# A change to a kernel

A Trainium2 kernel in Tile for eight cores. Each change is traced through the code before it is run; then its result is given, and at the end why.

## The inputs

From the reference program:

~~~python
D_MODEL = 2048
BATCH = 1
SEQ = 256
DEPTH = 2
GRID_W = 64
CTX_LEN = 256
HEAD_DIM = 128
H_A = 4
WIN_H = 8
WIN_W = 16
H_B = 8
KV_B = 2
H_C = 4
DC = HEAD_DIM // 2
Q_BLOCK = 128
ROPE_THETA = 10000.0
EPS = 1e-6
A_W = H_A * HEAD_DIM
B_QW = H_B * HEAD_DIM
B_KW = KV_B * HEAD_DIM
C_W = H_C * HEAD_DIM
GATE_W = 3 * D_MODEL
SPLITS = (A_W, A_W, A_W, A_W, B_QW, B_KW, B_KW, B_QW, C_W, C_W, C_W, C_W, GATE_W)
N_IN = sum(SPLITS)
kernel_name = "hybrid_natten_gqa_diffattn_prefix_dit"
_drawn_inputs = setup_float32
def setup_float32(seed: int = 0) -> dict:
    key = jax.random.key(0)
    ks = jax.random.split(key, 24)
    f32 = jnp.float32
    sd = D_MODEL ** -0.5
    def nrm(k, shape, s):
        return jax.random.normal(k, shape, f32) * s
    return {
        "x": nrm(ks[0], (BATCH, SEQ, D_MODEL), 1.0),
        "c": nrm(ks[1], (BATCH, D_MODEL), 1.0),
        "ctx": nrm(ks[2], (BATCH, CTX_LEN, D_MODEL), 1.0),
        "c_ctx": nrm(ks[3], (D_MODEL,), 1.0),
        "norm_w": 1.0 + nrm(ks[4], (DEPTH, D_MODEL), 0.02),
        "w_ada": nrm(ks[5], (DEPTH, D_MODEL, 3 * D_MODEL), 0.5 * sd),
        "b_ada": nrm(ks[6], (DEPTH, 3 * D_MODEL), 0.01),
        "w_in": nrm(ks[7], (DEPTH, D_MODEL, N_IN), sd),
        "b_gate": nrm(ks[8], (DEPTH, GATE_W), 0.01),
        "rpb": nrm(ks[9], (DEPTH, H_A, 2 * WIN_H - 1, 2 * WIN_W - 1), 0.02),
        "q_norm_w": 1.0 + nrm(ks[10], (DEPTH, HEAD_DIM), 0.02),
        "k_norm_w": 1.0 + nrm(ks[11], (DEPTH, HEAD_DIM), 0.02),
        "lam_q1": nrm(ks[12], (DEPTH, DC), 0.1),
        "lam_k1": nrm(ks[13], (DEPTH, DC), 0.1),
        "lam_q2": nrm(ks[14], (DEPTH, DC), 0.1),
        "lam_k2": nrm(ks[15], (DEPTH, DC), 0.1),
        "subln_w": 1.0 + nrm(ks[16], (DEPTH, HEAD_DIM), 0.02),
        "w_bo_a": nrm(ks[17], (DEPTH, A_W, D_MODEL), A_W ** -0.5),
        "w_bo_b": nrm(ks[18], (DEPTH, B_QW, D_MODEL), B_QW ** -0.5),
        "w_bo_c": nrm(ks[19], (DEPTH, C_W, D_MODEL), C_W ** -0.5),
        "w_out": nrm(ks[20], (DEPTH, D_MODEL, D_MODEL), sd),
        "final_norm_w": 1.0 + nrm(ks[21], (D_MODEL,), 0.02),
    }
def setup_float32(seed=0):
    import zlib
    import numpy as np
    out = dict(_drawn_inputs(seed))
    spreads = {}
    factors = {'norm_w': 8.0,
     'b_ada': 8.0,
     'b_gate': 8.0,
     'rpb': 8.0,
     'q_norm_w': 8.0,
     'k_norm_w': 8.0,
     'lam_q1': 7.184,
     'lam_k1': 5.605,
     'lam_q2': 6.353,
     'lam_k2': 8.0,
     'subln_w': 8.0,
     'final_norm_w': 2.763}
    for name, (base, spread) in spreads.items():
        noise = np.random.default_rng([zlib.crc32(name.encode()), seed]).standard_normal(out[name].shape)
        drawn = base * np.exp(spread * noise) if base else spread * noise
        out[name] = __import__('jax').numpy.asarray(drawn.astype(out[name].dtype))
    for name, factor in factors.items():
        out[name] = (out[name] * factor).astype(out[name].dtype)
    return out
def setup_inputs():
    return {k: jnp.asarray(v).astype(jnp.bfloat16) for k, v in setup_float32(0).items()}
~~~

## The kernel

This version passes the check below.

~~~python
import math
import numpy as np
import concourse.bass as bass
import concourse.tile as tile
from concourse import mybir
BF = mybir.dt.bfloat16
F16 = mybir.dt.float16
F32 = mybir.dt.float32
I32 = mybir.dt.int32
AF = mybir.ActivationFunctionType
OP = mybir.AluOpType
AX = mybir.AxisListType
GROUP = [list(range(8))]
EPS = 1e-6
ENGINES = [mybir.EngineType.PE, mybir.EngineType.SP, mybir.EngineType.Activation, mybir.EngineType.DVE, mybir.EngineType.Pool]
def input_shard_spec():
    return {}
def _tables():
    pos = np.arange(256)
    row, col = (pos // 64).astype(np.float32), (pos % 64).astype(np.float32)
    def angles(rot):
        n = rot // 4
        inv = (10000.0 ** (-np.arange(n, dtype=np.float32) / n)).astype(np.float32)
        return np.concatenate([row[:, None] * inv, col[:, None] * inv], -1)
    ab, ac = angles(128), angles(64)
    cos_b = np.concatenate([np.cos(ab)] * 2, -1)
    sin_b = np.concatenate([-np.sin(ab), np.sin(ab)], -1)
    cos_c = np.concatenate([np.cos(ac)] * 4, -1)
    sin_c = np.concatenate([-np.sin(ac), np.sin(ac)] * 2, -1)
    t = np.zeros((8, 128, 4, 2, 128), np.float32)
    s = np.zeros((8, 128, 8), np.float32)
    m = np.zeros((8, 128, 256), np.float32)
    c = np.arange(64)
    st = np.clip(c - 8, 0, 48)
    inwin = (c[None] >= st[:, None]) & (c[None] < st[:, None] + 16)
    wmask = np.where(inwin, 0.0, -1e30).astype(np.float32)
    wmask = np.tile(wmask, (2, 4))
    for p in range(8):
        is_c = p >= 4
        tabs = [cos_c if is_c else np.ones_like(cos_c), sin_c if is_c else np.zeros_like(sin_c), cos_b, sin_b]
        for i, a in enumerate(tabs):
            t[p, :, i] = a.reshape(2, 128, 128).transpose(1, 0, 2)
        lo = np.arange(128) < 64
        if is_c:
            s[p, :, 0] = np.where(lo, 64 ** -0.5, 0)
            s[p, :, 1] = np.where(lo, 0, 64 ** -0.5)
        else:
            s[p, :, 0] = 128 ** -0.5
            s[p, :, 1] = 128 ** -0.5
            m[p] = wmask
        s[p, :, 2] = 1.0 if is_c else 0.0
        s[p, :, 3] = 0.0 if is_c else 1.0
    return t.reshape(8, 128, 1024), s, m
def kernel(tc, ins, outs):
    from contextlib import ExitStack
    with ExitStack() as es:
        es.enter_context(tc.manual_schedule(engines=set(ENGINES)))
        _body(tc, ins, outs, es)
def _body(tc, ins, outs, es):
    import ml_dtypes
    nc = tc.nc
    out = outs[0]
    V, S, G, T, SP = nc.vector, nc.scalar, nc.gpsimd, nc.tensor, nc.sync
    pid = SP.partition_id()
    grp = SP.snap(pid // 4)
    hd = SP.snap(pid % 4)
    tabs_np, sc_np, mask_np = _tables()
    d_tab = nc.inline_tensor(tabs_np, name="c_tab")
    d_sc = nc.inline_tensor(sc_np, name="c_sc")
    d_mask = nc.inline_tensor(mask_np.astype(ml_dtypes.bfloat16), name="c_mask")
    cp = es.enter_context(tc.sbuf_pool(name="cp", bufs=1))
    wp = es.enter_context(tc.sbuf_pool(name="wp", bufs=1))
    ap_ = es.enter_context(tc.sbuf_pool(name="act", bufs=1))
    tp = es.enter_context(tc.sbuf_pool(name="tmp", bufs=2))
    pacc = es.enter_context(tc.psum_pool(name="pacc", bufs=4))
    ptr = es.enter_context(tc.psum_pool(name="ptr", bufs=2))
    psc = es.enter_context(tc.psum_pool(name="psc", bufs=2))
    def acc(n=512):
        return pacc.tile([128, n], F32, tag="acc", name="acc")
    def ptile(dt=F32, n=512):
        return ptr.tile([128, n], dt, tag="tr", name="tr")
    def after(inst, dep, why):
        tc.add_manual_dep(inst.ins, dep.ins.name, mybir.DependencyInfo(
            mybir.DependencyClass.Sync, mybir.DependencyReason.DATA), reason=why)
    chain = []
    IN_FLIGHT = 3.4
    def wdma(dst, src, paced=True, dep=None):
        n = 1
        for d in src.shape:
            n *= d
        cost = max(0.36, n * 2 / 333e3 * (2 if src.shape[-1] < 256 else 1))
        i = SP.dma_start(out=dst, in_=src)
        if dep is not None:
            after(i, dep, "order")
        if paced:
            tot = 0.0
            for prev, c in reversed(chain):
                if tot >= IN_FLIGHT:
                    after(i, prev, "pace")
                    break
                tot += c
        chain.append((i, cost))
        return i
    w_in, w_ada = ins["w_in"], ins["w_ada"]
    ident_t = cp.tile([128, 128], F32, name="ident")
    ident = ident_t[:]
    V.memset(ident, 1.0)
    ones_f = cp.tile([128, 128], F32, name="ones_f")
    V.memset(ones_f[:], 1.0)
    G.affine_select(out=ident, in_=ident, pattern=[[1, 128]], compare_op=OP.is_equal, fill=0.0, base=0, channel_multiplier=-1)
    warm = cp.tile([128, 1], F32, name="warm")
    rows0 = cp.tile([32, 128], BF, name="rows0")
    SP.dma_start(out=rows0[0:16, :], in_=ins["c"].rearrange("o (k p) -> (o k) p", p=128))
    SP.dma_start(out=rows0[16:32, :], in_=ins["c_ctx"].rearrange("(k p) -> k p", p=128))
    S.activation(warm[:], ones_f[:, 0:1], AF.Tanh)
    ada_w = {}
    def load_ada(l, parts, paced, first=False):
        src = w_ada[l].rearrange("(k p) n -> p k n", p=128)
        for j in parts:
            for h in range(2):
                t = (wp.tile([128, 8, 256], BF, name="ada", tag="wg%d_%d" % (j, h)) if first
                     else ap_.tile([128, 8, 256], BF, name="ada", tag="adas%d" % h))
                wdma(t[:], src[:, 8 * h:8 * h + 8, bass.ds(pid * 256 + 2048 * j, 256)], paced)
                ada_w[l, j, h] = t
    xT = ap_.tile([128, 2, 512], F32, name="xT")
    xown = ap_.tile([128, 4, 256], BF, name="xown", tag="qT0_1")
    for t in range(4):
        srcd = (ins["ctx"] if t < 2 else ins["x"])[0, (t % 2) * 128:(t % 2) * 128 + 128, bass.ds(pid * 256, 256)]
        wdma(xown[:, t, :], srcd, False)
    load_ada(0, (1,), False, first=True)
    rows1 = cp.tile([14, 256], BF, name="rows1")
    own_s = bass.ds(pid * 256, 256)
    SP.dma_start(out=rows1[0:6, :], in_=ins["b_ada"].rearrange("l (j n) -> (l j) n", j=3)[:, own_s])
    SP.dma_start(out=rows1[6:12, :], in_=ins["b_gate"].rearrange("l (j n) -> (l j) n", j=3)[:, own_s])
    SP.dma_start(out=rows1[12:14, :], in_=ins["norm_w"][:, own_s])
    rows2 = cp.tile([2, 128], BF, name="rows2")
    SP.dma_start(out=rows2[:], in_=ins["subln_w"][:, :])
    load_ada(0, (0,), True, first=True)
    identb = cp.tile([128, 128], BF, name="identb")
    identh = cp.tile([128, 128], F16, name="identh")
    V.tensor_copy(identb[:], ident)
    V.tensor_copy(identh[:], ident)
    ones_b = cp.tile([128, 1], BF, name="ones_b")
    V.memset(ones_b[:], 1.0)
    def rsqrt(dst, v, n, between=None):
        yi = tp.tile([128, n], I32, tag="rsq_i%d" % n, name="yi")
        y = tp.tile([128, n], F32, tag="rsq_y%d" % n, name="y")
        t = tp.tile([128, n], F32, tag="rsq_t%d" % n, name="t")
        V.tensor_scalar(yi[:], v.bitcast(I32), 1, None, op0=OP.logical_shift_right)
        V.tensor_scalar(y[:].bitcast(I32), yi[:], -1.0, float(0x5F1FFFF9), op0=OP.mult, op1=OP.add)
        c0 = 0.703952253
        for it, (a, b) in enumerate(((-c0, c0 * 2.38924456), (-0.5, 1.5))):
            V.tensor_tensor(t[:], y[:], y[:], op=OP.mult)
            if between:
                between()
            V.scalar_tensor_tensor(t[:], t[:], a, v, op0=OP.mult, op1=OP.mult)
            if between:
                between()
            V.scalar_tensor_tensor(dst if it else y[:], t[:], b, y[:], op0=OP.add, op1=OP.mult)
    def allgather(dst, src, *, pattern="R p f -> S p R f"):
        with tc.collective(replica_groups=GROUP, shared_outs=[dst], sems=1) as cc:
            (recv,) = cc.sems
            inc = cc.remote_dma_broadcast_einops(dst, src, remote_sem=recv, repeat=pattern)
            cc.wait_inc(recv, inc, acquire=[dst])
    def interleave(filler, steps, ratio=1):
        for _ in steps:
            for _ in range(ratio):
                next(filler, None)
    def drain_gen(g):
        for _ in g:
            pass
    p0 = ptile(BF, 64)
    T.transpose(p0[:, 0:32], rows0[:], identb[0:32, 0:32])
    vec0 = cp.tile([128, 32], F32, name="vec0")
    V.tensor_copy(vec0[:], p0[:, 0:32])
    csilu = cp.tile([128, 32], F32, name="csilu")
    cth = cp.tile([128, 32], F32, name="cth")
    S.activation(cth[:], vec0[:], AF.Tanh, scale=0.5)
    V.scalar_tensor_tensor(csilu[:], cth[:], 1.0, vec0[:], op0=OP.add, op1=OP.mult)
    cvec = cp.tile([128, 16, 4], F16, name="cvec")
    for i in range(2):
        cs = csilu[:, 16 * i:16 * i + 16]
        V.tensor_scalar(cvec[:, :, 2 * i], cs, 0.5, None, op0=OP.mult)
        V.scalar_tensor_tensor(cvec[:, :, 2 * i + 1], cs, 0.5, cvec[:, :, 2 * i], op0=OP.mult, op1=OP.subtract)
    ada_out = {}
    def ada_cols(l, js):
        for j in js:
            pt = ptile(F32, 16)
            for b in range(2):
                for k in range(16):
                    T.matmul(pt[:, 4 * b:4 * b + 4], ada_w[l, j, k // 8][:, k % 8, b * 128:(b + 1) * 128], cvec[:, k, :],
                             start=k == 0, stop=k == 15)
            o = cp.tile([128, 2, 2], F32, name="ada_%d_%d" % (l, j))
            V.tensor_reduce(o[:], pt[:, 0:8].rearrange("p (b i h) -> p b i h", b=2, i=2), axis=AX.X, op=OP.add)
            bia = vec1[:, 0:28].rearrange("p (b n) -> p b n", b=2)[:, :, 3 * l + j:3 * l + j + 1].to_broadcast([128, 2, 2])
            V.tensor_tensor(o[:], o[:], bia, op=OP.add)
            ada_out[l, j] = o
            yield
    def amul(dst, l):
        nw = vec1[:, 0:28].rearrange("p (b n) -> p b n", b=2)[:, :, 12 + l:13 + l].to_broadcast([128, 2, 2])
        return V.scalar_tensor_tensor(dst.rearrange("p (b i) -> p b i", b=2), ada_out[l, 1][:], 1.0, nw,
                                      op0=OP.add, op1=OP.mult)
    ss0 = cp.tile([128, 4], F32, name="ss0")
    sall0 = cp.tile([128, 8, 4], F32, name="sall_0")
    rstd0 = cp.tile([128, 4], F32, name="rstd0")
    rb0 = [ap_.tile([128, 256], F32, name="rb0_%d" % i, tag="sz%d" % i) for i in range(2)]
    def bcast_cols(cols):
        n = cols.shape[1]
        ps = ptile(F32, 256)
        for i in range(n):
            dgt = tp.tile([128, 128], F32, tag="dgt", name="dgt", bufs=4)
            V.tensor_scalar(dgt[:], ident, cols[:, i:i + 1], None, op0=OP.mult)
            T.matmul(ps[:, i * 128:(i + 1) * 128], ones_f[:], dgt[:], start=True, stop=True)
        return ps
    def own_T():
        for b in range(2):
            pt = ptile(BF, 512)
            for t in range(4):
                T.transpose(pt[:, t * 128:(t + 1) * 128], xown[:, t, b * 128:(b + 1) * 128], identb[:])
            V.tensor_copy(xT[:, b, :], pt[:])
    own_T()
    for t in range(4):
        jk = tp.tile([128, 256], BF, tag="w1k", name="jk", bufs=4)
        S.activation(jk[:], xown[:, t, :], AF.Square, accum_out=ss0[:, t:t + 1])
    allgather(sall0[:], ss0[:])
    tot0 = tp.tile([128, 4], F32, tag="tot", name="tot0")
    V.tensor_reduce(tot0[:], sall0[:].rearrange("p r f -> p f r"), axis=AX.X, op=OP.add)
    V.tensor_scalar(tot0[:], tot0[:], 1.0 / 2048, EPS, op0=OP.mult, op1=OP.add)
    rsqrt(rstd0[:], tot0[:], 4)
    def row0(s):
        V.tensor_copy(rb0[s][:], bcast_cols(rstd0[:, 2 * s:2 * s + 2])[:, 0:256])
    row0(0)
    p1 = ptile(BF, 32)
    for b in range(2):
        T.transpose(p1[:, 14 * b:14 * b + 14], rows1[:, 128 * b:128 * b + 128], identb[0:14, 0:14])
    T.transpose(p1[:, 28:30], rows2[:], identb[0:2, 0:2])
    vec1 = cp.tile([128, 30], F32, name="vec1")
    V.tensor_copy(vec1[:], p1[:, 0:30])
    bgh = cp.tile([128, 2, 6], F32, name="bgh")
    V.tensor_scalar(bgh[:], vec1[:, 0:28].rearrange("p (b n) -> p b n", b=2)[:, :, 6:12], 0.5, None, op0=OP.mult)
    drain_gen(ada_cols(0, (1, 0)))
    a0 = cp.tile([128, 4], F32, name="a0")
    c_done = amul(a0[:], 0)
    w_qkv, w_z, w_g, w_bo, w_o = {}, {}, {}, {}, {}
    NCH = [(0, 2), (2, 4), (4, 8), (8, 12), (12, 16)]
    chunk_of = {k: i for i, (a, b) in enumerate(NCH) for k in range(a, b)}
    def wq(k, a, b):
        i = chunk_of[k]
        return w_qkv[i][:, k - NCH[i][0], a:b]
    def load_qkv(l, chunks, dep=None, parts=(0, 1, 2, 3, 4, 5)):
        src = w_in[l].rearrange("(k p) n -> p k n", p=128)
        base = pid * 128 + grp * 4096
        offs = [base, 2048 + pid * 128, base + 512, 3072 + grp * 128, base + 1024, 3328 + grp * 128]
        for i in chunks:
            a, b = NCH[i]
            if 0 in parts:
                w_qkv[i] = wp.tile([128, b - a, 768], BF, name="wqkv", tag="wqkv%d" % i)
            for g in parts:
                wdma(w_qkv[i][:, :, g * 128:(g + 1) * 128], src[:, a:b, bass.ds(offs[g], 128)], dep=dep)
    def load_z(l):
        src = w_in[l].rearrange("(k p) n -> p k n", p=128)
        for h in range(2):
            w_z[h] = wp.tile([128, 8, 256], BF, name="wz", tag="wz%d" % h)
            for i, o in enumerate([pid * 128 + grp * 4096 + 1536, 3584 + pid * 128]):
                wdma(w_z[h][:, :, i * 128:(i + 1) * 128], src[:, 8 * h:8 * h + 8, bass.ds(o, 128)])
    def load_g(l, js):
        src = w_in[l].rearrange("(k p) n -> p k n", p=128)
        for j in js:
            for h in range(2):
                w_g[j, h] = wp.tile([128, 8, 256], BF, name="wg", tag="wg%d_%d" % (j, h))
                wdma(w_g[j, h][:], src[:, 8 * h:8 * h + 8, bass.ds(6656 + 2048 * j + pid * 256, 256)])
    def load_o(l):
        col = bass.ds(pid * 256, 256)
        def kp(n):
            return ins[n][l].rearrange("(k p) n -> p k n", p=128)[:, :, col]
        for h in range(2):
            w_bo[h] = wp.tile([128, 8, 256], BF, name="wbo", tag="wbo%d" % h)
            w_o[h] = wp.tile([128, 8, 256], BF, name="wo", tag="wo%d" % h)
        wdma(w_bo[0][:, 0:4, :], kp("w_bo_a"))
        wdma(w_bo[0][:, 4:8, :], kp("w_bo_c"))
        wdma(w_bo[1][:], kp("w_bo_b"))
        for h in range(2):
            wdma(w_o[h][:], kp("w_out")[:, 8 * h:8 * h + 8, :])
    QK, VV = (0, 1, 2, 3), (4, 5)
    load_qkv(0, (0, 1), parts=QK)
    h_hi = [ap_.tile([128, 16, 256], F16, name="hhi%d" % s, tag="hhi%d" % s) for s in range(2)]
    h_lo = [ap_.tile([128, 16, 256], F16, name="hlo%d" % s, tag="ex%d" % (2 + s)) for s in range(2)]
    hown = [ap_.tile([128, 2, 2, 256], F16, name="hown%d" % s, tag="tmq%d" % s) for s in range(2)]
    def own_h(s):
        t32 = []
        for b in range(2):
            c_ = 2 * b + 1 - s
            t32.append(tp.tile([128, 256], F32, tag="w1k", name="t32", bufs=4))
            V.scalar_tensor_tensor(t32[b][:], xT[:, b, 256 * s:256 * s + 256], a0[:, c_:c_ + 1], rb0[s][:],
                                   op0=OP.mult, op1=OP.mult)
        sh = [ada_out[0, 0][:, b, 1 - s:2 - s] for b in range(2)]
        for b in range(2):
            S.activation(hown[s][:, 0, b, :], t32[b][:], AF.Identity, bias=sh[b])
        for b in range(2):
            last = V.scalar_tensor_tensor(hown[s][:, 1, b, :], t32[b][:], sh[b], hown[s][:, 0, b, :],
                                          op0=OP.add, op1=OP.subtract)
        dst = [h[s][:].rearrange("p (r b) t -> p r (b t)", b=2) for h in (h_hi, h_lo)]
        with tc.collective(replica_groups=GROUP, shared_outs=dst, sems=2) as cc:
            inc = [cc.remote_dma_broadcast_einops(dst[i], hown[s][:, i].rearrange("p b t -> p (b t)"), remote_sem=cc.sems[i],
                                                  repeat="R p f -> S p R f") for i in range(2)]
            for i in range(2):
                cc.wait_inc(cc.sems[i], inc[i], acquire=[dst[i]])
        return last
    lo_done = own_h(0)
    row0(1)
    load_qkv(0, (2,), dep=lo_done, parts=QK)
    load_qkv(0, (3, 4), parts=QK)
    scl = cp.tile([128, 8], F32, name="scl")
    wdma(scl[:], d_sc[bass.ds(pid, 1), :, :].rearrange("o p n -> (o p) n"))
    m1, m2, f_c, f_a = (scl[:, i:i + 1] for i in range(4))
    qkw = cp.tile([128, 2, 2, 128], BF, name="qkw")
    for i, n in enumerate(("q_norm_w", "k_norm_w")):
        wdma(qkw[:, i], ins[n].rearrange("l d -> (l d)").unsqueeze(0).to_broadcast([128, 256]).rearrange("p (l d) -> p l d", l=2))
    lamt = cp.tile([128, 4, 2, 64], BF, name="lamt")
    for i, n in enumerate(("lam_q1", "lam_k1", "lam_q2", "lam_k2")):
        wdma(lamt[:, i], ins[n].rearrange("l d -> (l d)").unsqueeze(0).to_broadcast([128, 128]).rearrange("p (l d) -> p l d", l=2))
    load_qkv(0, range(5), parts=VV)
    def prep(l, s, pss, tmaj, has_q=True, between=None):
        nq = 2 if has_q else 1
        n = 2 * nq
        srcs = [p.rearrange("p (q h d) -> p q h d", q=nq, h=2) for p in pss]
        ss = tp.tile([128, 4], F32, tag="sqs", name="sqs")
        for tt in range(2):
            for q in range(nq):
                jk = tp.tile([128, 128], BF, tag="sqj", name="sqj")
                S.activation(jk[:], srcs[tt][:, q, 1, :], AF.Square, accum_out=ss[:, tt * nq + q:tt * nq + q + 1])
        v = tp.tile([128, 4], F32, tag="sqv", name="sqv")
        if s == 0:
            for tt in range(2):
                S.copy(tmaj[:, tt, 0:nq, 0, :], srcs[tt][:, :, 0, :])
        else:
            t1 = [tp.tile([128, 2, 2, 128], F32, tag="rt1", name="rt1", bufs=1) for tt in range(1)]
        V.tensor_scalar(v[:, 0:n], ss[:, 0:n], 1.0 / 128, EPS, op0=OP.mult, op1=OP.add)
        rs = tp.tile([128, 4], F32, tag="sqr", name="sqr")
        rsqrt(rs[:, 0:n], v[:, 0:n], n, between)
        for tt in range(2):
            src, dst = srcs[tt], tmaj[:, tt]
            if s == 0:
                for q in range(nq):
                    V.scalar_tensor_tensor(dst[:, q, 1, :], src[:, q, 1, :], rs[:, tt * nq + q:tt * nq + q + 1],
                                           qkw[:, q + 2 - nq, l, :], op0=OP.mult, op1=OP.mult)
                continue
            cs = tab[:, :, tt, :]
            qb = tp.tile([128, 2, 128], F32, tag="w1k", name="qb", bufs=4)
            for q in range(2):
                V.scalar_tensor_tensor(qb[:, q, :], src[:, q, 1, :], rs[:, 2 * tt + q:2 * tt + q + 1], qkw[:, q, l, :],
                                       op0=OP.mult, op1=OP.mult)
            if tt:
                t1 = [tp.tile([128, 2, 2, 128], F32, tag="rt1", name="rt1", bufs=1)]
            t2 = tp.tile([128, 2, 2, 128], F32, tag="rt2", name="rt2", bufs=1)
            t1 = t1[0]
            ca = cs[:, 0, :].unsqueeze(1).to_broadcast([128, 2, 128])
            cb = cs[:, 2, :].unsqueeze(1).to_broadcast([128, 2, 128])
            for a in range(2):
                sb_ = cs[:, 3, 64 * a:64 * a + 64].unsqueeze(1).to_broadcast([128, 2, 64])
                G.tensor_tensor(t2[:, :, 1, 64 * a:64 * a + 64], qb[:, :, 64 * (1 - a):64 * (1 - a) + 64], sb_, op=OP.mult)
            V.tensor_tensor(t1[:, :, 0, :], src[:, :, 0, :], ca, op=OP.mult)
            for a in range(2):
                sc_ = cs[:, 1, :].rearrange("p (m a j) -> p m a j", m=2, a=2)[:, :, a, :]
                for q in range(2):
                    xi = src[:, q, 0, :].rearrange("p (m a j) -> p m a j", m=2, a=2)[:, :, 1 - a, :]
                    xo = t2[:, q, 0, :].rearrange("p (m a j) -> p m a j", m=2, a=2)[:, :, a, :]
                    V.tensor_tensor(xo, xi, sc_, op=OP.mult)
            V.tensor_tensor(t1[:, :, 1, :], qb[:], cb, op=OP.mult)
            V.tensor_tensor(dst, t1[:], t2[:], op=OP.add)
    def heads_T(l, tmaj, qT, kT, ko, has_q=True):
        hl = l == 0
        dt = F32 if hl else F16
        idn = ident if hl else identh[:]
        nq = 2 if has_q else 1
        for q in range(nq):
            isk = q == nq - 1
            for h in range(2):
                pt = ptile(dt, 256)
                for tt in range(2):
                    T.transpose(pt[:, tt * 128:(tt + 1) * 128], tmaj[:, tt, q, h, :], idn)
                if not isk:
                    S.copy(qT[:, h, 0, :], pt[:])
                    if hl:
                        V.tensor_tensor(qT[:, h, 1, :], pt[:], qT[:, h, 0, :], op=OP.subtract)
                else:
                    lst = [(0, m1), (1, m2)] if h == 0 else [(2, 128 ** -0.5)]
                    for i, sc in lst:
                        d = kT[:, i, 0, ko:ko + 256]
                        S.activation(d, pt[:], AF.Copy, scale=sc)
                        if hl:
                            V.scalar_tensor_tensor(kT[:, i, 1, ko:ko + 256], pt[:], sc, d, op0=OP.mult, op1=OP.subtract)
                yield
    def scores(l, s, qt, m, qT, kT, nk):
        ps = psc.tile([128, 512], F32, tag="sc", name="sc")
        h = 0 if m < 2 else 1
        terms = [(0, 0), (1, 0), (0, 1)] if l == 0 else [(0, 0)]
        bia = s == 1 and m == 0
        for i, (a, b) in enumerate(terms):
            T.matmul(ps[:, 0:nk], qT[:, h, a, qt * 128:(qt + 1) * 128], kT[:, m, b, 0:nk],
                     start=i == 0, stop=(i == len(terms) - 1) and not bia)
        if bia:
            T.matmul(ps[:, 256:512], identb[:], bias[l][:, qt, :], start=False, stop=True)
        return ps
    def softmax(ps, nk, tag):
        mx = tp.tile([128, 1], F32, tag="mx", name="mx", bufs=6)
        V.tensor_reduce(mx[:], ps[:, 0:nk], axis=AX.X, op=OP.max, negate=True)
        pe = tp.tile([128, 512], F16, tag="pe" + tag, name="pe")
        sm = tp.tile([128, 1], F32, tag="sm", name="sm", bufs=6)
        S.activation(pe[:, 0:nk], ps[:, 0:nk], AF.Exp, bias=mx[:], accum_out=sm[:])
        return pe, sm
    def recip(sm):
        r = tp.tile([128, 1], F32, tag="rs", name="rs", bufs=6)
        V.reciprocal(r[:], sm[:])
        return r
    def transpose_p(pn, nk, eng):
        pt = ptile(F16, 512)
        for j in range(nk // 128):
            T.transpose(pt[:, j * 128:(j + 1) * 128], pn[:, j * 128:(j + 1) * 128], identh[:])
        o = tp.tile([128, 512], F16, tag="pT", name="pT", bufs=3)
        if eng is S:
            S.copy(o[:, 0:nk], pt[:, 0:nk])
        else:
            V.tensor_copy(o[:, 0:nk], pt[:, 0:nk])
        return o
    def attend(l, s, qt, qT, kT, vt, szt, omine):
        nk = 512 if s else 256
        nj = nk // 128
        qs = slice(qt * 128, (qt + 1) * 128)
        pe1, s1 = softmax(scores(l, s, qt, 0, qT, kT, nk), nk, "1")
        pe2, s2 = softmax(scores(l, s, qt, 1, qT, kT, nk), nk, "2")
        yield
        pe3, s3 = softmax(scores(l, s, qt, 2, qT, kT, nk), nk, "3")
        r1, r2 = recip(s1), recip(s2)
        rl = tp.tile([128, 1], F32, tag="rl", name="rl")
        V.tensor_tensor(rl[:], r2[:], neglam[l][:], op=OP.mult)
        V.tensor_scalar(pe2[:, 0:nk], pe2[:, 0:nk], rl[:], None, op0=OP.mult)
        pa = tp.tile([128, 512], F16, tag="pa", name="pa")
        V.scalar_tensor_tensor(pa[:, 0:nk], pe1[:, 0:nk], r1[:], pe2[:, 0:nk], op0=OP.mult, op1=OP.add)
        yield
        r3 = recip(s3)
        V.tensor_scalar(pe3[:, 0:nk], pe3[:, 0:nk], r3[:], None, op0=OP.mult)
        yield
        pT = transpose_p(pa, nk, S)
        pT3 = transpose_p(pe3, nk, V)
        yield
        yield
        pv = acc(128)
        for j in range(nj):
            T.matmul(pv[:, 0:128], pT[:, j * 128:(j + 1) * 128], vt[j // 2][:, j % 2, 0:128], start=j == 0, stop=j == nj - 1)
        jk = tp.tile([128, 128], BF, tag="sqj", name="sqj")
        st = tp.tile([128, 3], F32, tag="ost", name="ost")
        S.activation(jk[:], pv[:, 0:128], AF.Square, accum_out=st[:, 0:1])
        pvs = tp.tile([128, 128], F32, tag="pvs", name="pvs", bufs=1)
        S.copy(pvs[:], pv[:, 0:128])
        pv3 = acc(128)
        for j in range(nj):
            T.matmul(pv3[:, 0:128], vt[j // 2][:, j % 2, 128:256], pT3[:, j * 128:(j + 1) * 128], start=j == 0, stop=j == nj - 1)
        V.scalar_tensor_tensor(omine[:, 1, qs], pv3[:, 0:128], 0.5, szt[:, 1, qs], op0=OP.mult, op1=OP.mult)
        yield
        V.tensor_scalar(st[:, 1:2], st[:, 0:1], 1.0 / 128, EPS, op0=OP.mult, op1=OP.add)
        rsqrt(st[:, 2:3], st[:, 1:2], 1)
        V.tensor_scalar(st[:, 2:3], st[:, 2:3], f_c, f_a, op0=OP.mult, op1=OP.add)
        on = tp.tile([128, 128], F16, tag="on", name="on")
        V.tensor_scalar(on[:], pvs[:], st[:, 2:3], None, op0=OP.mult)
        yield
        yield
        pt = ptile(F16, 128)
        T.transpose(pt[:], on[:], identh[:])
        V.scalar_tensor_tensor(omine[:, 0, qs], pt[:], subw[l][:], szt[:, 0, qs], op0=OP.mult, op1=OP.mult)
    def both(a, b, lag=3):
        a, b = iter(a), iter(b)
        live = [True, True]
        n = 0
        while any(live):
            for i, g in enumerate((a, b)):
                if live[i] and (i == 0 or n >= lag or not live[0]):
                    try:
                        next(g)
                        yield
                    except StopIteration:
                        live[i] = False
            n += 1
    def silu_z(s, h, szt):
        for b in range(2):
            ps = acc()
            for k in range(16):
                T.matmul(ps[:, 0:256], w_z[k // 8][:, k % 8, b * 128:(b + 1) * 128], h[:, k, :], start=k == 0, stop=k == 15)
                if k % 8 == 7 and k < 15:
                    yield
            th = tp.tile([128, 256], F32, tag="w1k", name="zth", bufs=4)
            S.activation(th[:], ps[:, 0:256], AF.Tanh, scale=0.5)
            V.scalar_tensor_tensor(szt[:, b, :], th[:], 1.0, ps[:, 0:256], op0=OP.add, op1=OP.mult)
            yield
    def gate_blocks(l, todo, tg):
        for j, b, s in todo:
            h = h_hi[s]
            ps = acc()
            for k in range(16):
                T.matmul(ps[:, 0:256], w_g[j, k // 8][:, k % 8, b * 128:(b + 1) * 128], h[:, k, :], start=k == 0, stop=k == 15)
                if k % 8 == 7 and k < 15:
                    yield
            S.activation(tg[s][:, j, b, :], ps[:, 0:256], AF.Tanh, scale=0.5, bias=bgh[:, b, 3 * l + j:3 * l + j + 1])
            yield
    def merge_y(oall, tg, ymine, t0, n):
        for b in range(2):
            tmp = []
            for j, wi, feats in ((0, 0, [(r, 0, r) for r in range(4)]),
                                 (2, 0, [(4 + r, 0, 4 + r) for r in range(4)]),
                                 (1, 1, [(r, 1, r) for r in range(8)])):
                ps = acc()
                for i, (r, which, kk) in enumerate(feats):
                    T.matmul(ps[:, 0:n], w_bo[wi][:, kk, b * 128:(b + 1) * 128], oall[:, r, which, :],
                             start=i == 0, stop=i == len(feats) - 1)
                t = tp.tile([128, 256], F32, tag="w1k", name="ym", bufs=4)
                V.scalar_tensor_tensor(t[:, 0:n], tg[:, j, b, t0:t0 + n], 1.0, ps[:, 0:n], op0=OP.add, op1=OP.mult)
                tmp.append(t)
            V.tensor_tensor(tmp[0][:, 0:n], tmp[0][:, 0:n], tmp[1][:, 0:n], op=OP.add)
            V.tensor_tensor(ymine[:, b, :], tmp[0][:, 0:n], tmp[2][:, 0:n], op=OP.add)
            yield
    def ag3(dst, src):
        allgather(dst.rearrange("p r a t -> p r (a t)"), src.rearrange("p a t -> p (a t)"))
    def qk_ctx_units(l, s, tmj, between=None):
        pq = [acc(), acc()]
        order = [(k, 0) for k in range(4)] + [(k, 1) for k in range(4)]
        order += [(k, i) for k in range(4, 16) for i in range(2)]
        for n, (k, i) in enumerate(order):
            for tt in range(2):
                T.matmul(pq[tt][:], (h_hi, h_lo)[i][s][:, k, tt * 128:(tt + 1) * 128], wq(k, 0, 512),
                         start=n == 0, stop=n == 31)
            if n % 2:
                yield
        prep(l, s, [pq[0][:], pq[1][:]], tmj, between=between)
    def v_units(s, v):
        for tt in range(2):
            pvv = acc(256)
            for k in range(16):
                T.matmul(pvv[:, 0:256], h_hi[s][:, k, tt * 128:(tt + 1) * 128], wq(k, 512, 768), start=k == 0, stop=k == 15)
                if k % 8 == 7 and k < 15:
                    yield
            S.copy(v[:, tt, :], pvv[:, 0:256])
            yield
    kT0 = ap_.tile([128, 3, 2, 512], F16, name="kT0", tag="kT0")
    v0 = [ap_.tile([128, 2, 256], F16, name="v0_%d" % s, tag="v%d" % s) for s in range(2)]
    qT0 = [ap_.tile([128, 2, 2, 256], F16, name="qT0_%d" % s, tag="qT0_%d" % s) for s in range(2)]
    sz = [ap_.tile([128, 2, 256], F32, name="sz%d" % s, tag="sz%d" % s) for s in range(2)]
    tg = [ap_.tile([128, 3, 2, 256], F16, name="tg%d" % s) for s in range(2)]
    omine = [ap_.tile([128, 2, 256], F16, name="omine%d" % s, tag="om%d" % s) for s in range(2)]
    ymine = [ap_.tile([128, 2, 256], F16, name="ymine%d" % s, tag="ym%d" % s) for s in range(2)]
    tmc0 = ap_.tile([128, 2, 2, 2, 128], F32, name="tm0_0", tag="tmq0")
    load_z(0)
    load_ada(0, (2,), True)
    tab = cp.tile([128, 4, 2, 128], F32, name="tab")
    wdma(tab[:], d_tab[bass.ds(pid, 1), :, :].rearrange("o p (i t d) -> p (o i) t d", i=4, t=2))
    wmask = cp.tile([128, 256], BF, name="wmask")
    wdma(wmask[:], d_mask[bass.ds(pid, 1), :, :].rearrange("o p n -> (o p) n"))
    rp_s = nc.dram_tensor("rpb_scratch", [2, 7, 64, 128], BF)
    bias = [cp.tile([128, 2, 256], BF, name="bias%d" % l) for l in range(2)]
    pads = []
    for l in range(2):
        pad = cp.tile([7, 128], BF, name="pad%d" % l)
        V.memset(pad[:], 0.0)
        SP.dma_start(out=pad[:, 48:79], in_=ins["rpb"][l, bass.ds(hd, 1), 4:11, :].rearrange("o r c -> (o r) c"))
        pads.append(pad)
    load_g(0, (0,))
    for l in range(2):
        wdma(rp_s[l], pads[l][:].unsqueeze(1).to_broadcast([7, 64, 128]))
    load_g(0, (1,))
    for l in range(2):
        for qt in range(2):
            for r2 in range(2):
                r = 2 * qt + r2
                base = rp_s[l, 3 - r:7 - r]
                src = bass.AP(tensor=base.tensor, offset=base.offset + 63, ap=[[127, 64], [64 * 128, 4], [1, 64]])
                wdma(bias[l][64 * r2:64 * r2 + 64, qt, :].rearrange("p (j k) -> p j k", j=4), src)
    load_ada(1, (1,), True)
    load_g(0, (2,))
    fw = cp.tile([128, 256], BF, name="fw")
    load_o(0)
    load_ada(1, (0,), True)
    load_ada(1, (2,), True)
    wdma(fw[:], ins["final_norm_w"][bass.ds(pid * 256, 256)].unsqueeze(0).to_broadcast([128, 256]))
    neglam, subw = [], []
    exl = [None, None]
    def lam_a():
        for l in range(2):
            pr = tp.tile([128, 2, 64], F32, tag="lamp", name="lamp", bufs=1)
            V.tensor_tensor(pr[:], lamt[:, 0::2, l, :], lamt[:, 1::2, l, :], op=OP.mult)
            sm = tp.tile([128, 2], F32, tag="lams", name="lams")
            V.tensor_reduce(sm[:], pr[:], axis=AX.X, op=OP.add)
            exl[l] = tp.tile([128, 2], F32, tag="lame", name="lame")
            S.activation(exl[l][:], sm[:], AF.Exp)
    def lam_b():
        for l in range(2):
            neglam.append(cp.tile([128, 1], F32, name="neglam%d" % l))
            subw.append(cp.tile([128, 1], F32, name="subw%d" % l))
        li = [0.8 - 0.6 * math.exp(-0.3 * l) for l in range(2)]
        for l in range(2):
            V.tensor_tensor(neglam[l][:], exl[l][:, 1:2], exl[l][:, 0:1], op=OP.subtract)
        for l in range(2):
            V.tensor_scalar(subw[l][:], vec1[:, 28 + l:29 + l], 0.5 * (1 - li[l]), f_c, op0=OP.mult, op1=OP.mult)
        for l in range(2):
            V.tensor_scalar(neglam[l][:], neglam[l][:], -li[l], f_c, op0=OP.add, op1=OP.mult)
        for l in range(2):
            V.scalar_tensor_tensor(subw[l][:], f_a, 0.5, subw[l][:], op0=OP.mult, op1=OP.add)
    def add_mask():
        for l in range(2):
            for qt in range(2):
                V.scalar_tensor_tensor(bias[l][:, qt, :], bias[l][:, qt, :], f_a, wmask[:], op0=OP.mult, op1=OP.add)
    for u, _ in enumerate(qk_ctx_units(0, 0, tmc0)):
        if u == 12:
            lam_a()
        if u == 14:
            lam_b()
            own_h(1)
    drain_gen(v_units(0, v0[0]))
    ht = heads_T(0, tmc0, qT0[0], kT0, 0)
    for _ in silu_z(0, h_hi[0], sz[0]):
        next(ht, None)
    drain_gen(ht)
    tmx0 = ap_.tile([128, 2, 2, 2, 128], F32, name="tm0_1", tag="tmq1")
    def fill_c():
        ad = [ada_cols(0, (2,)), ada_cols(1, (1,)), ada_cols(1, (0,)), ada_cols(1, (2,))]
        for u, _ in enumerate(qk_ctx_units(0, 1, tmx0)):
            if u in (2, 9, 13):
                drain_gen(ad.pop(0))
            yield
        yield from v_units(1, v0[1])
        add_mask()
        for u, _ in enumerate(silu_z(1, h_hi[1], sz[1])):
            if u == 1:
                drain_gen(ad.pop(0))
            yield
    fc = fill_c()
    interleave(fc, both(attend(0, 0, 0, qT0[0], kT0, v0, sz[0], omine[0]),
                        attend(0, 0, 1, qT0[0], kT0, v0, sz[0], omine[0])))
    oall = [ap_.tile([128, 8, 2, 256], F16, name="oall%d" % s, tag="ex%d" % s) for s in range(2)]
    ag3(oall[0][:], omine[0][:])
    drain_gen(fc)
    load_qkv(1, range(5))
    load_z(1)
    qT0x = ap_.tile([128, 2, 2, 256], F16, name="qT0x", tag="qT0_1")
    yall = [ap_.tile([128, 8, 2, 256], F16, name="yall%d" % s, tag="ex%d" % (2 + s)) for s in range(2)]
    g0 = cp.tile([128, 2, 2], F32, name="g0h")
    V.tensor_scalar(g0[:], ada_out[0, 2][:], 0.5, None, op0=OP.mult)
    a1 = cp.tile([128, 4], F32, name="a1")
    amul(a1[:], 1)
    hmine = [ap_.tile([128, 2, 256], F16, name="hmine%d" % s, tag="hm%d" % s) for s in range(2)]
    smine = [cp.tile([128, 2], F32, name="smine%d" % s) for s in range(2)]
    sall = [cp.tile([128, 8, 2], F32, name="sall%d" % s) for s in range(2)]
    rst = [cp.tile([128, 2], F32, name="rst%d" % s) for s in range(2)]
    def x_steps(l, tmx, qT, kT, v):
        yield from heads_T(l, tmx, qT, kT, 256)
        yield from both(attend(l, 1, 0, qT, kT, v, sz[1], omine[1]),
                        attend(l, 1, 1, qT, kT, v, sz[1], omine[1]))
    def rstd_of(every, rs):
        tot = tp.tile([128, 2], F32, tag="tot", name="tot")
        V.tensor_reduce(tot[:], every[:].rearrange("p r f -> p f r"), axis=AX.X, op=OP.add)
        V.tensor_scalar(tot[:], tot[:], 1.0 / 2048, EPS, op0=OP.mult, op1=OP.add)
        rsqrt(rs[:], tot[:], 2)
    def res_out(s):
        sq = tp.tile([128, 2, 256], BF, tag="w1k", name="sqx", bufs=4)
        for b in range(2):
            ps = acc()
            for k in range(16):
                T.matmul(ps[:, 0:256], w_o[k // 8][:, k % 8, b * 128:(b + 1) * 128], yall[s][:, k // 2, k % 2, :],
                         start=k == 0, stop=k == 15)
                if k == 7:
                    yield
            xs = xT[:, b, 256 * s:256 * s + 256]
            V.scalar_tensor_tensor(xs, ps[:, 0:256], g0[:, b, 1 - s:2 - s], xs, op0=OP.mult, op1=OP.add)
            S.activation(sq[:, b, :], xs, AF.Square)
            yield
        pss = ptile(F32, 16)
        for tt in range(2):
            for b in range(2):
                T.matmul(pss[:, tt:tt + 1], sq[:, b, tt * 128:(tt + 1) * 128], ones_b[:], start=b == 0, stop=b == 1)
        V.tensor_copy(smine[s][:], pss[:, 0:2])
        allgather(sall[s][:], smine[s][:])
    def send_h(s):
        rstd_of(sall[s], rst[s])
        yield
        rb = bcast_cols(rst[s][:])
        for b in range(2):
            hx = tp.tile([128, 256], F32, tag="w1k", name="hx", bufs=4)
            c_ = 2 * b + 1 - s
            V.scalar_tensor_tensor(hx[:], xT[:, b, 256 * s:256 * s + 256], a1[:, c_:c_ + 1], rb[:, 0:256],
                                   op0=OP.mult, op1=OP.mult)
            S.activation(hmine[s][:, b, :], hx[:], AF.Identity, bias=ada_out[1, 0][:, b, 1 - s:2 - s])
        allgather(h_hi[s][:].rearrange("p (r b) t -> p r (b t)", b=2), hmine[s][:].rearrange("p b t -> p (b t)"))
    def fill_x():
        yield from gate_blocks(0, [(j, b, 0) for j in range(3) for b in range(2)], tg)
        yield from merge_y(oall[0], tg[0], ymine[0], 0, 256)
        ag3(yall[0][:], ymine[0][:])
        yield from gate_blocks(0, [(0, b, 1) for b in range(2)], tg)
        yield from res_out(0)
        yield from gate_blocks(0, [(1, 0, 1)], tg)
        yield from send_h(0)
        yield from gate_blocks(0, [(1, 1, 1), (2, 0, 1), (2, 1, 1)], tg)
    fx = fill_x()
    interleave(fx, x_steps(0, tmx0, qT0x, kT0, v0))
    ag3(oall[1][:], omine[1][:])
    drain_gen(fx)
    load_g(1, range(3))
    drain_gen(merge_y(oall[1], tg[1], ymine[1], 0, 256))
    ag3(yall[1][:], ymine[1][:])
    xres = ap_.tile([128, 2, 256], F32, name="xres", tag="qT0_0")
    gb = ap_.tile([128, 256], F32, name="gb")
    kT1 = ap_.tile([128, 3, 1, 512], F16, name="kT1", tag="kT0")
    qT1 = ap_.tile([128, 2, 1, 256], F16, name="qT1", tag="qT0_1")
    v1 = [ap_.tile([128, 2, 256], F16, name="v1_%d" % s, tag="v%d" % s) for s in range(2)]
    tmc = ap_.tile([128, 2, 1, 2, 128], F16, name="tmc", tag="tmq0")
    tmx = ap_.tile([128, 2, 2, 2, 128], F16, name="tmx", tag="tmq1")
    pc = [acc(), acc()]
    def kv_c(tt):
        for k in range(16):
            T.matmul(pc[tt][:], h_hi[0][:, k, tt * 128:(tt + 1) * 128], wq(k, 256, 768), start=k == 0, stop=k == 15)
        S.copy(v1[0][:, tt, :], pc[tt][:, 256:512])
    kv_c(0)
    drain_gen(res_out(1))
    kv_c(1)
    prep(1, 0, [p[:, 0:256] for p in pc], tmc, has_q=False)
    sh1 = send_h(1)
    next(sh1)
    for tt in range(2):
        pt = ptile(F32, 256)
        for b in range(2):
            T.transpose(pt[:, b * 128:(b + 1) * 128], xT[:, b, 256 + tt * 128:256 + tt * 128 + 128], ident)
        V.tensor_copy(xres[:, tt, :], pt[:])
    drain_gen(sh1)
    load_o(1)
    gps = bcast_cols(ada_out[1, 2][:, :, 0])
    V.tensor_scalar(gb[:], gps[:], 0.5, None, op0=OP.mult)
    drain_gen(heads_T(1, tmc, None, kT1, 0, has_q=False))
    pq = [acc(), acc()]
    for k in range(16):
        for tt in range(2):
            T.matmul(pq[tt][:], h_hi[1][:, k, tt * 128:(tt + 1) * 128], wq(k, 0, 512), start=k == 0, stop=k == 15)
    prep(1, 1, [pq[0][:], pq[1][:]], tmx)
    drain_gen(v_units(1, v1[1]))
    def fill1():
        yield from silu_z(1, h_hi[1], sz[1])
        yield from gate_blocks(1, [(j, b, 1) for j in range(3) for b in range(2)], tg)
    f1 = fill1()
    interleave(f1, x_steps(1, tmx, qT1, kT1, v1))
    ag3(oall[1][:], omine[1][:])
    drain_gen(f1)
    yq = [ap_.tile([128, 2, 128], F16, name="yq%d" % i, tag="hm%d" % i) for i in range(2)]
    yaq = [ap_.tile([128, 8, 2, 128], F16, name="yaq%d" % i, tag="ex%d" % (2 + i)) for i in range(2)]
    fall = [ap_.tile([128, 8, 256], F16, name="fall%d" % i, tag="hhi%d" % i) for i in range(2)]
    for i in range(2):
        drain_gen(merge_y(oall[1][:, :, :, i * 128:(i + 1) * 128], tg[1], yq[i], i * 128, 128))
        ag3(yaq[i][:], yq[i][:])
    fin = ap_.tile([128, 2, 256], F16, name="fin", tag="ym0")
    xf = ap_.tile([128, 2, 256], F32, name="xf", tag="sz0")
    fss = cp.tile([128, 2], F32, name="fss")
    fsa = cp.tile([128, 8, 2], F32, name="fsa")
    rsf = cp.tile([128, 2], F32, name="rsf")
    for tt in range(2):
        ps = acc(256)
        for k in range(16):
            T.matmul(ps[:, 0:256], yaq[tt][:, k // 2, k % 2, :], w_o[k // 8][:, k % 8, :], start=k == 0, stop=k == 15)
        V.tensor_tensor(xf[:, tt, :], ps[:, 0:256], gb[:], op=OP.mult)
        V.tensor_tensor(xf[:, tt, :], xf[:, tt, :], xres[:, tt, :], op=OP.add)
        jf = tp.tile([128, 256], F32, name="jf", tag="w1k", bufs=4)
        S.activation(jf[:], xf[:, tt, :], AF.Square, accum_out=fss[:, tt:tt + 1])
        V.tensor_tensor(fin[:, tt, :], xf[:, tt, :], fw[:], op=OP.mult)
        allgather(fall[tt][:], fin[:, tt, :])
    allgather(fsa[:], fss[:])
    rstd_of(fsa, rsf)
    for tt in range(2):
        ot = ap_.tile([128, 8, 256], BF, name="ot%d" % tt, tag="adas%d" % tt)
        V.tensor_scalar(ot[:], fall[tt][:], rsf[:, tt:tt + 1], None, op0=OP.mult)
        SP.dma_start(out=out[0, tt * 128:(tt + 1) * 128, :], in_=ot[:].rearrange("p r n -> p (r n)"))
~~~

## The check

Each version is built for the chip and then run in the instruction-level simulator with its race detector on. The run must end, and the outputs must be finite and agree with the reference within bounds. A version can fail by a data race, a semaphore race, a deadlock, NaN or inf, wrong values, a read of memory that it has not written, or a refusal by the build. The simulator fills memory that was never written with NaN and refuses most reads of bytes that still belong to an earlier tile. Tile gives a tile its slot at its first write; tiles of one tag take their slots in the order in which the code first writes them, while other ready work may be reordered; a deadlock over slots is found when the kernel is built.

## Change 1, to the kernel above

~~~diff
--- before.py
+++ after.py
@@ -520,10 +520,10 @@
             yield
     def ag3(dst, src):
         allgather(dst.rearrange("p r a t -> p r (a t)"), src.rearrange("p a t -> p (a t)"))
-    def qk_ctx_units(l, s, tmj, between=None):
+    def qk_ctx_units(l, s, tmj, head, between=None):
         pq = [acc(), acc()]
-        order = [(k, 0) for k in range(4)] + [(k, 1) for k in range(4)]
-        order += [(k, i) for k in range(4, 16) for i in range(2)]
+        order = [(k, 0) for k in range(head)] + [(k, 1) for k in range(head)]
+        order += [(k, i) for k in range(head, 16) for i in range(2)]
         for n, (k, i) in enumerate(order):
             for tt in range(2):
                 T.matmul(pq[tt][:], (h_hi, h_lo)[i][s][:, k, tt * 128:(tt + 1) * 128], wq(k, 0, 512),
@@ -607,33 +607,33 @@
         for l in range(2):
             for qt in range(2):
                 V.scalar_tensor_tensor(bias[l][:, qt, :], bias[l][:, qt, :], f_a, wmask[:], op0=OP.mult, op1=OP.add)
-    for u, _ in enumerate(qk_ctx_units(0, 0, tmc0)):
+    for u, _ in enumerate(qk_ctx_units(0, 0, tmc0, 4)):
         if u == 12:
             lam_a()
         if u == 14:
             lam_b()
             own_h(1)
     drain_gen(v_units(0, v0[0]))
-    ht = heads_T(0, tmc0, qT0[0], kT0, 0)
-    for _ in silu_z(0, h_hi[0], sz[0]):
-        next(ht, None)
-    drain_gen(ht)
     tmx0 = ap_.tile([128, 2, 2, 2, 128], F32, name="tm0_1", tag="tmq1")
+    ad = [ada_cols(0, (2,)), ada_cols(1, (1,)), ada_cols(1, (0,)), ada_cols(1, (2,))]
     def fill_c():
-        ad = [ada_cols(0, (2,)), ada_cols(1, (1,)), ada_cols(1, (0,)), ada_cols(1, (2,))]
-        for u, _ in enumerate(qk_ctx_units(0, 1, tmx0)):
-            if u in (2, 9, 13):
+        zc = silu_z(0, h_hi[0], sz[0])
+        for u, _ in enumerate(qk_ctx_units(0, 1, tmx0, 8)):
+            yield
+            if u in (5, 6, 7, 8):
+                next(zc)
+                yield
+            if u in (9, 13):
                 drain_gen(ad.pop(0))
-            yield
         yield from v_units(1, v0[1])
         add_mask()
-        for u, _ in enumerate(silu_z(1, h_hi[1], sz[1])):
-            if u == 1:
-                drain_gen(ad.pop(0))
-            yield
+        yield from silu_z(1, h_hi[1], sz[1])
+    def c_steps():
+        yield from heads_T(0, tmc0, qT0[0], kT0, 0)
+        yield from both(attend(0, 0, 0, qT0[0], kT0, v0, sz[0], omine[0]),
+                        attend(0, 0, 1, qT0[0], kT0, v0, sz[0], omine[0]))
     fc = fill_c()
-    interleave(fc, both(attend(0, 0, 0, qT0[0], kT0, v0, sz[0], omine[0]),
-                        attend(0, 0, 1, qT0[0], kT0, v0, sz[0], omine[0])))
+    interleave(fc, c_steps())
     oall = [ap_.tile([128, 8, 2, 256], F16, name="oall%d" % s, tag="ex%d" % s) for s in range(2)]
     ag3(oall[0][:], omine[0][:])
     drain_gen(fc)
@@ -644,7 +644,6 @@
     g0 = cp.tile([128, 2, 2], F32, name="g0h")
     V.tensor_scalar(g0[:], ada_out[0, 2][:], 0.5, None, op0=OP.mult)
     a1 = cp.tile([128, 4], F32, name="a1")
-    amul(a1[:], 1)
     hmine = [ap_.tile([128, 2, 256], F16, name="hmine%d" % s, tag="hm%d" % s) for s in range(2)]
     smine = [cp.tile([128, 2], F32, name="smine%d" % s) for s in range(2)]
     sall = [cp.tile([128, 8, 2], F32, name="sall%d" % s) for s in range(2)]
@@ -689,7 +688,12 @@
             S.activation(hmine[s][:, b, :], hx[:], AF.Identity, bias=ada_out[1, 0][:, b, 1 - s:2 - s])
         allgather(h_hi[s][:].rearrange("p (r b) t -> p r (b t)", b=2), hmine[s][:].rearrange("p b t -> p (b t)"))
     def fill_x():
-        yield from gate_blocks(0, [(j, b, 0) for j in range(3) for b in range(2)], tg)
+        for u, _ in enumerate(gate_blocks(0, [(j, b, 0) for j in range(3) for b in range(2)], tg)):
+            if u in (3, 9):
+                drain_gen(ad.pop(0))
+            if u == 9:
+                amul(a1[:], 1)
+            yield
         yield from merge_y(oall[0], tg[0], ymine[0], 0, 256)
         ag3(yall[0][:], ymine[0][:])
         yield from gate_blocks(0, [(0, b, 1) for b in range(2)], tg)
~~~

### Trace

1. The hunks, in order.
 - `qk_ctx_units` takes `head`. The order of (k, hi/lo) pairs changes with it; the buffers are the two `acc` banks `pq`.
 - The first call passes 4. The standalone `silu_z(0, h_hi[0], sz[0])`, interleaved with `heads_T`, is removed.
 - `ad` moves out of `fill_c`. `fill_c` now holds `zc = silu_z(0, ...)`, advanced after u = 5, 6, 7, 8 with an extra `yield` each time, and pops `ad` at u = 9 and 13. `silu_z(1)` runs without a pop.
 - `c_steps` puts `heads_T(0, tmc0, ...)` in front of the two ctx `attend` generators and is interleaved with `fc`. It touches `qT0[0]`, `kT0`, `sz[0]`, `omine[0]`.
 - `amul(a1[:], 1)` moves into `fill_x` at u = 9, where the last two `ad` generators are popped at u = 3 and 9. These touch the `adas0`/`adas1` slots and the `tr` banks.

2. Does `head` keep the accumulation complete? With head = 8, `order` has 8 + 8 + 2·8 = 32 pairs, n = 0..31. `start=n == 0` and `stop=n == 31` still mark the ends. The yield on odd n gives u = 0..15, sixteen yields, with `prep` on the seventeenth `next`. With head = 4 the count is 8 + 24 = 32, as before. `h_lo[1]` is read from n = 8 instead of n = 4, and `own_h(1)` has filled it by its own collective. This hunk closes on the count of 32.

3. Are the `ada` columns written before their readers? The pops give (0,2) and (1,1) in `fill_c`, then (1,0) and (1,2) in `fill_x`. `g0` reads `ada_out[0, 2]` after `drain_gen(fc)`. `amul(a1[:], 1)` reads `ada_out[1, 1]`, popped in `fill_c`, and writes `a1` before `send_h(0)` runs. `send_h` reads `ada_out[1, 0]`, popped at u = 3 of `gate_blocks`. `bcast_cols(ada_out[1, 2]...)` comes after `drain_gen(fx)`. The twelve yields of `gate_blocks` (six blocks, two each) reach u = 9. All readers follow their writers.

4. Do the delayed pops jam the SP queue? The `adas` tags have one slot each, so `load_ada(1,(2,))` on SP waits for `ada_cols(1,(0,))`, now in `fill_x` at u = 3. Behind it on SP stand `fw`, `load_qkv(1)` and `load_z(1)`. Up to u = 3 `gate_blocks` reads only `w_g[0, ...]`, loaded by `load_g(0, (0,))` ahead of it, and `x_steps` begins with transposes of `tmx0` and with `bias`, also loaded earlier. For the pop at u = 9 of `fill_c`, `load_ada(1,(1,))` waits on `ada_cols(0,(2,))`; behind it are `load_g(0,(2,))` and `load_o(0)`, which no earlier PE instruction reads. The weights of `load_qkv(1)` are first read in `kv_c(0)`. No cycle appears.

5. Do the four `acc` banks suffice? While `zc` is half through a block, `pq` holds two and `zc` one; `attend` takes `pv`, then `pv3`. `pv` is read by `AF.Square` and `S.copy(pvs[:], ...)`, both of which depend only on `pv`, so its bank comes free for `pv3`. There is no circular wait. The old code also held `pq` across the four `pv`/`pv3` tiles, so a bank is reused when released rather than by strict rotation.

6. Is `sz[0]` written before `attend` reads it? The removed loop had finished `silu_z(0)` before any `attend` step. Now both run in `interleave(fc, c_steps())`, where `for _ in steps` runs step k first and `next(filler, None)`, call it F_k, after it.
 `c_steps`: `heads_T` with `has_q=True` yields 2·2 = 4 times, steps 1 to 4. Then `both` with lag 3: a1, a2, a3 at steps 5, 6, 7; a4, b1 at 8, 9; a5, b2 at 10, 11; a6 at 12.
 `attend` has five yields before `pv = acc(128)`: after `pe2`, after `pa`, after scaling `pe3`, and two after the transposes. So a6, at step 12, carries `V.scalar_tensor_tensor(omine[:, 1, qs], pv3[:, 0:128], 0.5, szt[:, 1, qs], ...)`, with qt = 0 and qs = 0:128. It reads `sz[0][:, 1, 0:128]`.

7. The filler by hand. In `fill_c` the `yield` comes first: F1 to F6 are units u = 0 to 5.
 - F7: resumes after u = 5, `next(zc)` (block b = 0, k = 0..7), yield.
 - F8: unit u = 6.
 - F9: `next(zc)`, k = 8..15, Tanh, writes `szt[:, 0, :]`.
 - F10: u = 7.
 - F11: `next(zc)`, block b = 1, k = 0..7.
 - F12: u = 8.
 - F13: `next(zc)`, k = 8..15, writes `szt[:, 1, :]`.
 The b = 1 half of `sz[0]` is therefore first written at F13, after step 13. Step 12 reads it before F12. The read stands ahead of its only writer in the code.

8. Does anything order or fill it otherwise? Dependencies are recorded in code order, and with no earlier writer of these bytes the read at step 12 gets nothing to wait for; the later write merely waits for the read. The body runs under `tc.manual_schedule` on all five engines, and moving a write over an earlier read of the same bytes would break that recorded order. The tile itself has its slot since F9, through the b = 0 write.
 What lies there? Tag `sz0` was held by `rb0[0]`, `[128, 256]` F32, bytes 0..1023 of the slot. `sz[0]` is `[128, 2, 256]` F32, 2048 bytes, and `szt[:, 1, 0:128]` is bytes 1024..1535. `rb0[0]` never reached those, and the later tenant `xf` comes at the end. These bytes have never been written, so the simulator holds NaN there.

9. The other reads of `sz[0]`: b6 falls in step 18, after F13, and is good. a9, which reads `szt[:, 0, 0:128]`, runs in that same step, after F9, and is good, and so is b9, which reads `szt[:, 0, 128:256]` later still. Only a6 is early. Its result fills `omine[0][:, 1, 0:128]`, which `ag3(oall[0][:], omine[0][:])` sends to all cores, so on every core half of the ctx group-B outputs would carry it.

10. Weighing: step 7 fixes the order by generator counts alone, so the fault is met on every schedule. The other moved pieces (`ad`, `amul`, banks, SP queue) close. The forecast is a read of never-written bytes of `sz[0]`; NaN downstream in `omine[0]` is its consequence, and the read is met first.

Verdict before the run: it reads memory that it has not written, or goes out of bounds (chance of passing: 4 in 100).

### Result

The version read memory that it had not written, or went out of bounds.

~~~text
concourse.bass_interp.WorkerFailure: Worker process crashed during simulation: 1 (exit code 1), 2 (exit code 1), 4 (exit code 1), 5 (exit code 1), 6 (exit code 1), 7 (exit code 1), 8 (exit code 1)
Worker 1 raised RuntimeError: Attempt to read data for sbuf tensor sz0_380 (id: 67) accessed memory that's uninitialized
(The other workers' errors are in this exception's `raised`, and on stderr.)
~~~

## Trying a fix

Steps 6 to 8 found this: the message's `sz0_380` is the slot of `sz[0]`, whose b = 1 half a6 reads at step 12, before F13 writes it. `u in (5, 6, 7, 8)` sets it off; the fourth `next(zc)` has to fall by F11, which starting at u = 3 gives.

~~~diff
--- before.py
+++ after.py
@@ -621,5 +621,5 @@
         for u, _ in enumerate(qk_ctx_units(0, 1, tmx0, 8)):
             yield
-            if u in (5, 6, 7, 8):
+            if u in (3, 4, 5, 6):
                 next(zc)
                 yield
~~~

F1 to F4 are u = 0 to 3, and the `next(zc)` calls fall at F5, F7, F9 and F11. Both halves of `sz[0]` thus precede a6 at step 12. Still four extra yields, so u = 9 stays at F14. `zc` holds one `acc` bank beside `pq` and is done before `pv`. The remaining risk is a fault in the moved `ada` pops that the crash hid; the weights' waits appear to close. Chance of passing: 88 in 100.

The patched version passed the check.

The run confirms that the count of F11 before step 12 suffices and that no second fault showed; the patched version was not run on a chip. The patch cures the fault and adds no wait beyond the data's own. It gives up only the later placing of `silu_z(0)`, two units earlier now, still inside `fill_c`. Dropping the extra `yield` after `next(zc)` would also do: by the code's count the fourth part then falls at F10.

## Why change 1 failed

The deciding rule is Tile's: a read depends only on writes traced before it, so a sole writer that comes later in the code cannot be waited for.

In the first kernel the separate loop `for _ in silu_z(0, h_hi[0], sz[0])` ended before any `attend`, which protected both halves.

A chip would be harmed (not run): unrelated bytes would be multiplied into `omine[0]` and sent to all cores.

The trace in hindsight. The forecast was right, by the real cause. Step 7 decided it, with the count of step 6. Recounted, both hold, as do the orders of step 9 and the byte ranges of step 8. The pass of the patched version settles the doubt of step 4 for the checker: the later `ad` pops build and run there without deadlock. It does not test step 5's case, since `zc` ends there at F11, while `pv` is first taken in step 12. For that case the failing version itself speaks: it reached the simulator, and a deadlock over slots would have been found when it was built. Step 8's remark on `tc.manual_schedule` rests on a reading of its name; the code order alone carries the finding.

To carry over. When a producer moves from before a consumer loop into a filler generator interleaved with it, count the yields of both sides and check that the call which writes each slice is traced before the step which reads it.
